# A change to a kernel

A Trainium2 kernel in Tile for eight cores. Each change is traced through the code before it is run; then its result is given, and at the end why.

## The inputs

From the reference program:

~~~python
D_MODEL = 2048
BATCH = 1
SEQ = 256
DEPTH = 2
HEAD_DIM = 128
BLOCK = 128
A_HEADS = D_MODEL // (2 * HEAD_DIM)
DILATED_GROUPS = ((128, 1), (512, 4), (2048, 16))
B_HEADS = D_MODEL // (2 * HEAD_DIM)
MLA_Q_LORA = 512
MLA_KV_LORA = 256
MLA_NOPE = 128
MLA_ROPE = 64
MLA_V = 128
C_HEADS = D_MODEL // HEAD_DIM
PEER_HEADS = 8
PEER_N_KEYS = 128
PEER_N_EXPERTS = PEER_N_KEYS * PEER_N_KEYS
PEER_TOPK = 16
PEER_QUERY_DIM = 256
PEER_HALF = PEER_QUERY_DIM // 2
PEER_CHUNK = 128
ROPE_THETA = 10000.0
LN_EPS = 1e-5
RMS_EPS = 1e-6
NEG_INF = -1e30
DN_ALPHA = (2 * DEPTH) ** 0.25
DN_BETA = (8 * DEPTH) ** -0.25
N_EVEN = (DEPTH + 1) // 2
N_ODD = DEPTH // 2
A_QKV = 3 * A_HEADS * HEAD_DIM
EVEN_IN = A_QKV + MLA_Q_LORA + MLA_KV_LORA + MLA_ROPE
EVEN_MIX = A_HEADS * HEAD_DIM + B_HEADS * MLA_V
ODD_IN = 3 * C_HEADS * HEAD_DIM
ODD_MIX = C_HEADS * HEAD_DIM
kernel_name = "hybrid_dilated_mla_stickbreak_peer_deepnorm"
_drawn_inputs = setup_float32
def setup_float32(seed: int = 0) -> dict:
    key = jax.random.key(0)
    ks = jax.random.split(key, 16)
    f32 = jnp.float32
    def nrm(k, shape, scale):
        return jax.random.normal(k, shape, f32) * scale
    return {
        "x": nrm(ks[0], (BATCH, SEQ, D_MODEL), 1.0),
        "a_w_in": nrm(ks[1], (N_EVEN, D_MODEL, EVEN_IN), D_MODEL ** -0.5),
        "b_q_norm": 1.0 + nrm(ks[2], (N_EVEN, MLA_Q_LORA), 0.01),
        "b_w_q_b": nrm(ks[3], (N_EVEN, MLA_Q_LORA, B_HEADS * (MLA_NOPE + MLA_ROPE)), MLA_Q_LORA ** -0.5),
        "b_kv_norm": 1.0 + nrm(ks[4], (N_EVEN, MLA_KV_LORA), 0.01),
        "b_w_kv_b": nrm(ks[5], (N_EVEN, MLA_KV_LORA, B_HEADS * (MLA_NOPE + MLA_V)), MLA_KV_LORA ** -0.5),
        "ab_w_out": nrm(ks[6], (N_EVEN, EVEN_MIX, D_MODEL), DN_BETA * EVEN_MIX ** -0.5),
        "c_w_in": nrm(ks[7], (N_ODD, D_MODEL, ODD_IN), D_MODEL ** -0.5),
        "c_w_out": nrm(ks[8], (N_ODD, ODD_MIX, D_MODEL), DN_BETA * ODD_MIX ** -0.5),
        "peer_w_query": nrm(ks[9], (DEPTH, D_MODEL, PEER_HEADS * PEER_QUERY_DIM), D_MODEL ** -0.5),
        "peer_sub_keys": nrm(ks[10], (DEPTH, PEER_HEADS, 2, PEER_N_KEYS, PEER_HALF), PEER_HALF ** -0.5),
        "peer_u": nrm(ks[11], (DEPTH, PEER_N_EXPERTS, D_MODEL), D_MODEL ** -0.5),
        "peer_v": nrm(ks[12], (DEPTH, PEER_N_EXPERTS, D_MODEL), DN_BETA),
        "ln_gain": 1.0 + nrm(ks[13], (DEPTH, 2, D_MODEL), 0.01),
        "ln_bias": nrm(ks[14], (DEPTH, 2, D_MODEL), 0.01),
    }
def setup_float32(seed=0):
    import zlib
    import numpy as np
    out = dict(_drawn_inputs(seed))
    spreads = {}
    factors = {'b_q_norm': 5.438, 'b_kv_norm': 4.971}
    for name, (base, spread) in spreads.items():
        noise = np.random.default_rng([zlib.crc32(name.encode()), seed]).standard_normal(out[name].shape)
        drawn = base * np.exp(spread * noise) if base else spread * noise
        out[name] = __import__('jax').numpy.asarray(drawn.astype(out[name].dtype))
    for name, factor in factors.items():
        out[name] = (out[name] * factor).astype(out[name].dtype)
    return out
def setup_inputs():
    return {k: jnp.asarray(v).astype(jnp.bfloat16) for k, v in setup_float32(0).items()}
~~~

## The kernel

This version passes the check below. Parts that the changes do not touch are left out, as marked.

~~~python
import math
from contextlib import ExitStack
import numpy as np
import ml_dtypes
import concourse.bass as bass
from concourse import mybir
BF = mybir.dt.bfloat16
HF = mybir.dt.float16
F32 = mybir.dt.float32
U32 = mybir.dt.uint32
AF = mybir.ActivationFunctionType
OP = mybir.AluOpType
AX = mybir.AxisListType
ALPHA = 4.0 ** 0.25
LN_EPS = 1e-5
RMS_EPS = 1e-6
NEG = -1e30
GROUPS = [list(range(8))]
CORES = ("core_a", "core_b", "hbm")
def input_shard_spec():
    return {
        "b_w_q_b": (None, None, CORES),
        "b_w_kv_b": (None, None, CORES),
        "c_w_out": (None, CORES, None),
        "peer_w_query": (None, None, CORES),
        "peer_sub_keys": (None, CORES, None, None, None),
        "peer_u": (None, CORES, None),
        "peer_v": (None, CORES, None),
    }
def _constants():
    t = np.arange(256)
    def tables(half):
        inv = 10000.0 ** (-np.arange(half, dtype=np.float64) / half)
        ang = (t[:, None].astype(np.float32) * inv[None, :].astype(np.float32)).astype(np.float64)
        return np.cos(ang), np.sin(ang)
    def by_chunk(a):
        return a.reshape(2, 128, -1).transpose(1, 0, 2).reshape(128, -1)
    ca, sa = tables(64)
    cm, sm = tables(32)
# ... lines 40 to 58 left out
LP=[None]
class Weave:
    COLUMN = 0.0665 / 128
    def __init__(self):
        self.now = self.dma = self.end = self.due = 0.0
        self.free = dict.fromkeys(("pe", "dve", "act", "pool"), 0.0)
        self.flags, self.chains = {}, []
        self.writes, self.reads, self.before, self.rings = {}, {}, {}, {}
        self.table = None
    def add(self, gen, prio):
        self.chains.append([prio, 0.0, None, gen])
        self.chains.sort(key=lambda c: c[0])
    def mark(self, name):
        print("MARK %-10s now %.1f -> %.1f" % (name, self.now+8.7, max(self.end,self.due)+8.7))
        self.flags[name] = max(self.end, self.due)
    def mark_at(self, name, t):
        self.flags[name] = t
    def load(self, name, cost):
        self.dma = max(self.dma, self.now + 1.3) + cost
        self.flags[name] = self.dma + 1.9
    @staticmethod
    def _span(ap):
        width = 4 if ap.dtype in (F32, U32) else 2
        lo = ap.offset
        hi = lo + sum(d[0] * (d[1] - 1) for d in list(ap.ap)[1:]) + 1
        return ap.tensor.name, lo * width, hi * width
    def _latest(self, table, ap, eng):
        name, lo, hi = self._span(ap)
        return max((t + (0.13 if e == eng else 0.17) for a, b, t, e in table.get(name, ()) if a < hi and lo < b), default=0.0)
    def _note(self, table, ap, t, eng):
        name, lo, hi = self._span(ap)
        table.setdefault(name, []).append((lo, hi, t, eng))
        del table[name][:-48]
    def slot(self, tag, name, bufs):
        ring = self.rings.setdefault(tag, [])
        ring.append(name)
        if len(ring) > bufs:
            self.before[name] = ring.pop(0)
    def last_use(self, name):
        return max((t for tab in (self.writes, self.reads) for _, _, t, _ in tab.get(name, ())), default=0.0)
    def room(self, tag, bufs):
        ring = self.rings.get(tag, ())
        return self.last_use(ring[0]) + 0.1 if len(ring) >= bufs else 0.0
    def issue(self, eng, op, args, kw):
# ... lines 103 to 136 left out
        self.end = max(self.end, t)
    def sent(self, name, dst, src):
        t = max(self.free["pool"], self._latest(self.writes, src, "pool"))
        self.free["pool"] = t + 0.06
        size = math.prod(dst.shape) * (4 if dst.dtype == F32 else 2)
        self.dma = max(self.dma, t + 0.35) + 1.46 * size / 524288
        self.flags["s_" + name] = t
        self.flags[name] = self.dma + 1.8
        print("MARK SENT_%-10s now %.1f sent %.1f dma %.1f -> %.1f" % (name, self.now+8.7, t+8.7, self.dma+8.7, self.flags[name]+8.7))
        self._note(self.writes, dst, self.dma + 1.8, "dma")
    def _due(self, c):
        t = c[1]
        for n in c[2] or ():
            if isinstance(n, float):
                t = max(t, n)
                continue
            if n not in self.flags:
                return None
            t = max(t, self.flags[n])
        return t
    def run(self):
        while self.chains:
            due = [(self._due(c), c) for c in self.chains]
            ready = [(t, c) for t, c in due if t is not None and t <= self.now]
            if not ready:
                ts = [t for t, c in due if t is not None]
                assert ts, [c[2] for c in self.chains]
                self.now = min(ts)
                continue
            self.due, c = ready[0]
            self.end = 0.0
            try:
                r = next(c[3])
            except StopIteration:
                self.chains.remove(c)
                continue
            self.now = max(self.now, self.free["pe"])
            print("PECE", LP[0], "%.2f" % (self.free["pe"] + 8.7), "0", c[0], c[3].__name__)
            if isinstance(r, tuple):
                c[1], c[2] = max(self.due, self.end), r
                continue
            t = max(self.due, self.end) if r.get("wait", True) else self.now
            c[1], c[2] = t + r.get("lat", 0.0), None
class Timed:
    def __init__(self, engine, weave, key):
        self.engine, self.weave, self.key = engine, weave, key
    def __getattr__(self, op):
        f = getattr(self.engine, op)
        def call(*args, **kw):
            r = f(*args, **kw)
            self.weave.issue(self.key, op, args, kw)
            return r
        return call
class Banks:
    def __init__(self, pool, weave, bufs):
        self.pool, self.weave, self.bufs = pool, weave, bufs
    def tile(self, shape, dtype, name, tag):
        t = self.pool.tile(shape, dtype, name=name, tag=tag)
        self.weave.slot(tag, t.tensor.name, self.bufs)
        return t
def kernel(tc, ins, outs):
    nc = tc.nc
    out = outs[0]
    pid = nc.sync.partition_id()
    const = _constants()
    id_d = nc.inline_tensor(const["id"], name="own_id")
# ... lines 203 to 205 left out
    CH = range(2)
    M = 0.0665
    U = dict
    W = Weave()
    T, V, S, G = (Timed(e, W, k) for e, k in ((nc.tensor, "pe"), (nc.vector, "dve"), (nc.scalar, "act"), (nc.gpsimd, "pool")))
    dep = mybir.DependencyInfo(mybir.DependencyClass.Sync, mybir.DependencyReason.DATA)
    with ExitStack() as es:
        cp = es.enter_context(tc.sbuf_pool(name="cp", bufs=1))
        xp = es.enter_context(tc.sbuf_pool(name="xp", bufs=1))
        utp = es.enter_context(tc.sbuf_pool(name="utp", bufs=16))
        stp = es.enter_context(tc.sbuf_pool(name="stp", bufs=10))
        usp = es.enter_context(tc.sbuf_pool(name="usp", bufs=3))
        bigp = es.enter_context(tc.sbuf_pool(name="bigp", bufs=4))
        pp = es.enter_context(tc.sbuf_pool(name="pp", bufs=1))
        lp = es.enter_context(tc.sbuf_pool(name="lp", bufs=1))
        w0_cm = tc.sbuf_pool(name="w0", bufs=1)
        w0 = w0_cm.__enter__()
        wp = None
        ps_t = Banks(es.enter_context(tc.psum_pool(name="ps_t", bufs=3)), W, 3)
        ps_m = Banks(es.enter_context(tc.psum_pool(name="ps_m", bufs=3)), W, 3)
        ps_s = Banks(es.enter_context(tc.psum_pool(name="ps_s", bufs=2)), W, 2)
        x_f = [xp.tile([128, 1024], F32, name=f"x_f{c}") for c in CH]
        ff = [xp.tile([128, 8, 256], HF, name=f"ff{c}") for c in CH]
        pr = [xp.tile([16, 8, 48], HF, name=f"pr{c}") for c in CH]
        gr = [xp.tile([128, 8, 256], HF, name=f"gr{c}") for c in CH]
        lat_f = [x_f[c][:, 0:832] for c in CH]
        x_all = [x_f[c][:].bitcast(HF).rearrange("p (r k t) -> p k r t", r=8, t=16) for c in CH]
        es.enter_context(tc.manual_schedule())
        last_pe = [None]
        def mm(o_, l_, r_, first, last):
            last_pe[0] = T.matmul(o_, l_, r_, start=first, stop=last)
            LP[0] = last_pe[0].ins.name
            return last_pe[0]
        def mmx(o_, l_, c, k, first, last):
            mm(o_.rearrange("p (r t) -> p r t", t=16), l_, x_all[c][:, k], first, last)
        a_w = ins["a_w_in"]
        idb_t = cp.tile([128, 128], BF, name="idb_t")
        nc.sync.dma_start(out=idb_t[:], in_=id_d[:, :])
        idb = idb_t[:]
        x_nat = []
        def load_x(c):
            t_ = bigp.tile([128, 2048], BF, name="x_nat", tag="big")
            nc.sync.dma_start(out=t_[:], in_=ins["x"][0, c * 128 : (c + 1) * 128, :])
            x_nat.append(t_)
        load_x(0)
        w_lat = utp.tile([128, 16, 104], BF, name="w_lat", tag="ut")
        nc.sync.dma_start(
            out=w_lat[:],
            in_=a_w[0, :, bass.ds(pid * 104 + 3072, 104)].rearrange("(k p) n -> p k n", p=128),
        )
        load_x(1)
        w_a = []
        def load_wa(s, after=None):
            t_ = utp.tile([128, 16, 128], BF, name="w_a", tag="ut")
            d = nc.sync.dma_start(
                out=t_[:],
                in_=a_w[0, :, bass.ds(pid * 128 + 1024 * s, 128)].rearrange("(k p) n -> p k n", p=128),
            )
            w_a.append(t_)
            if after is not None:
                tc.add_manual_dep(d.ins, after.ins.name, dep, reason="the latents go first")
            W.load(f"wa{s}", 2.9)
# ... lines 268 to 270 left out
        W.dma = 7.1
        cl, cd, ct = (cp.tile([128, const[n].shape[1]], F32, name="c_" + n) for n in ("lat", "dil", "late"))
        gains = w0.tile([6, 128], BF, name="gains")
        nc.gpsimd.dma_start(out=gains[0:4, :], in_=ins["b_q_norm"][0].rearrange("(c p) -> c p", p=128))
        nc.gpsimd.dma_start(out=gains[4:6, :], in_=ins["b_kv_norm"][0].rearrange("(c p) -> c p", p=128))
        ln_raw = w0.tile([128, 128], BF, name="ln_raw")
        nc.gpsimd.dma_start(out=ln_raw[0:64, :], in_=ins["ln_gain"].rearrange("l s (k p) -> (l s k) p", p=128))
        nc.gpsimd.dma_start(out=ln_raw[64:128, :], in_=ins["ln_bias"].rearrange("l s (k p) -> (l s k) p", p=128))
        wq_raw = w0.tile([128, 4, 192], BF, name="wq_raw")
        wkv_raw = w0.tile([128, 2, 256], BF, name="wkv_raw")
        x_own = usp.tile([128, 2048], BF, name="x_own", tag="uraw")
        cos_m, sin_m = (cl[:, i * 64 : i * 64 + 64].rearrange("p (c i) -> p c i", c=2) for i in range(2))
        idf_t = cp.tile([128, 128], F32, name="idf_t")
        idh_t = cp.tile([128, 128], HF, name="idh_t")
        idf, idh = idf_t[:], idh_t[:]
        V.tensor_copy(out=idf, in_=idb)
        V.tensor_copy(out=idh, in_=idb)
        mask_b = cl[:, 128:384].bitcast(BF).rearrange("p (c k) -> p c k", c=2)
        cos_a, sin_a = (cd[:, i * 128 : i * 128 + 128].rearrange("p (c i) -> p c i", c=2) for i in range(2))
        mask_a = cd[:, 256:768].rearrange("p (c k) -> p c k", c=2)
        tri = ct[:, 0:128]
        ones_t = cp.tile([128, 128], F32, name="ones_t")
        inv_t = cp.tile([128, 128], F32, name="inv_t")
# ... lines 294 to 296 left out
        iota4 = ct[:, 128:384].bitcast(HF).rearrange("p (n f) -> p n f", f=4)
        mask_c = ct[:, 384:640].bitcast(BF).rearrange("p (c k) -> p c k", c=2)
        half = cp.tile([128, 16], F32, name="half")
        V.memset(half[:], -0.5)
        pm_inv = cp.tile([128, 2], F32, name="pm_inv")
        V.memset(pm_inv[:, 0:1], 1.0 / 2048)
        V.memset(pm_inv[:, 1:2], -1.0 / 2048)
        euler = cp.tile([128, 16], F32, name="euler")
        V.memset(euler[:], math.e)
        cat = [pp.tile([128, 2, 128], HF, name=f"cat{c}") for c in CH]
        gT = cp.tile([128, 6], F32, name="gT")
        lnp = cp.tile([128, 2, 2, 2, 16], F32, name="lnp")
        lat = [w0.tile([128, 104], F32, name=f"lat{c}") for c in CH]
        wqb = utp.tile([128, 4, 192], F32, name="wqb", tag="ut")
        wkvb = utp.tile([128, 2, 256], F32, name="wkvb", tag="ut")
        qkT = w0.tile([128, 2, 256], HF, name="qkT")
        va = w0.tile([128, 2, 128], HF, name="va")
        rs = w0.tile([128, 2, 4], F32, name="rs")
        vb = w0.tile([128, 2, 128], HF, name="vb")
        mT = w0.tile([128, 2, 256], F32, name="mT")
        mR = w0.tile([64, 2, 256], F32, name="mR")
        slots = iter(range(99))
        all_recv = [b[c][:] for c in CH for b in (x_f, ff, pr, gr)]
        cc = es.enter_context(tc.collective(replica_groups=GROUPS, shared_outs=all_recv, sems=27))
        def send(to, dst, src, **pattern):
            W.sent(to, dst, src)
            sem = cc.sems[next(slots)]
            n = cc.remote_dma_broadcast_einops(dst, src, remote_sem=sem, **pattern)
            cc.wait_inc(sem, n, acquire=[dst])
        warm = cp.tile([128, 128], BF, name="warm")
        V.memset(warm[:], 0.0)
        xT = [None, None]
        xn = [None, None]
        hold = {}
        def start():
            for c in CH:
                yield (f"x{c}",)
                xT[c] = bigp.tile([128, 16, 128], BF, name="xT", tag="big")
                for g in range(2):
                    tp = ps_t.tile([128, 8, 128], BF, name="tp", tag="tp")
                    for i in range(8):
                        k = g * 8 + i
                        T.transpose(tp[:, i, :], x_nat[c][:, k * 128 : (k + 1) * 128], idb)
                    eng = V.tensor_copy if g == 0 else S.copy
                    eng(out=xT[c][:, g * 8 : g * 8 + 8, :], in_=tp[:])
                yield U()
                yield ("wlat",)
                pl = ps_m.tile([128, 104], F32, name="pl", tag="mm")
                for k in range(16):
                    mm(pl[:], xT[c][:, k, :], w_lat[:, k, :], k == 0, k == 15)
                hold[c] = V.tensor_copy(out=lat[c][:], in_=pl[:])
                send(f"lat{c}", lat_f[c].rearrange("p (r f) -> p r f", r=8), lat[c][:], repeat="R p f -> S p R f")
                W.mark(f"xT{c}")
                W.mark(f"held{c}")
                yield U()
            yield ("sm0",)
            tpp = ps_t.tile([128, 256], BF, name="tpp", tag="tp")
# ... lines 354 to 357 left out
            for c in range(4):
                if c < 2:
                    V.tensor_scalar(wqb[:, c, :], wq_raw[:, c, :], gT[:, c : c + 1], None, OP.mult)
                else:
                    S.activation(wqb[:, c, :], wq_raw[:, c, :], AF.Copy, scale=gT[:, c : c + 1])
# ... lines 363 to 366 left out
        def own_x():
            yield ("xo",)
            tpo = ps_t.tile([128, 16, 32], BF, name="tpo", tag="tp")
            for k in range(16):
                T.transpose(tpo[:, k, :], x_own[0:32, k * 128 : (k + 1) * 128], idb[0:32, 0:32])
            for c in CH:
                xn[c] = pp.tile([128, 16, 16], F32, name="xn", tag="xn", bufs=4)
                V.tensor_copy(out=xn[c][:], in_=tpo[:, :, c * 16 : c * 16 + 16])
            W.mark("xn")
            yield U()
        def softmax_av(c, z, mask, scale, v_b, dst, z_pe):
            w = 128 * (c + 1)
            s_ = w0.tile([128, 256], F32, name="s_", tag="s_", bufs=2)
            V.scalar_tensor_tensor(s_[:, :w], z, scale, mask[:, c, :w], OP.mult, OP.add)
            st = w0.tile([128, 4], F32, name="st", tag="sst", bufs=4)
            V.tensor_reduce(st[:, 1:2], s_[:, :w], axis=AX.X, op=OP.max, negate=True)
            S.activation(s_[:, :w], s_[:, :w], AF.Exp, bias=st[:, 1:2], scale=1.0, accum_out=st[:, 2:3])
            yield U()
            V.reciprocal(st[:, 3:4], st[:, 2:3])
            pb = w0.tile([128, 256], HF, name="pb", tag="pb", bufs=2)
            V.tensor_scalar(pb[:, :w], s_[:, :w], st[:, 3:4], None, OP.mult)
            yield U()
            tp_ = ps_t.tile([128, 2, 128], HF, name="tpa", tag="tp")
            pT = w0.tile([128, 2, 128], HF, name="pT", tag="pT", bufs=2)
            for kt in range(c + 1):
                T.transpose(tp_[:, kt, :], pb[:, kt * 128 : (kt + 1) * 128], idh)
            V.tensor_copy(out=pT[:, : c + 1], in_=tp_[:, : c + 1])
            yield U()
            po = ps_s.tile([128, 128], F32, name="po", tag="sm")
            for kt in range(c + 1):
                mm(po[:], v_b[:, kt, :], pT[:, kt, :], kt == 0, kt == c)
            S.copy(out=dst, in_=po[:])
            yield U()
        def dilated(c):
            pq = ps_m.tile([128, 2, 128], F32, name="pq", tag="mm")
            qk = w0.tile([128, 2, 2, 64], HF, name="qk", tag="qk", bufs=2)
            for s in range(3):
                yield (f"xT{c}", f"wa{s}") + (("dil0",) if c else ())
                if s == 2:
                    pq = ps_m.tile([128, 1, 128], F32, name="pqv", tag="mm")
# ... lines 407 to 415 left out
                yield ("rope",) + (("A0",) if c else ())
                by_half = lambda t: t.rearrange("p s (h i) -> p (s h) i", h=2)
                cb_ = cos_a[:, c, None, :].to_broadcast([128, 4, 64])
                sb_ = sin_a[:, c, None, :].to_broadcast([128, 4, 64])
                ra = w0.tile([128, 2, 2, 64], F32, name="ra", tag="ra")
                rb = w0.tile([128, 2, 2, 64], F32, name="rb", tag="rb")
                V.tensor_tensor(ra[:].rearrange("p s h i -> p (s h) i"), by_half(pq[:]), cb_, OP.mult)
                V.tensor_tensor(rb[:].rearrange("p s h i -> p (s h) i"), by_half(pq[:]), sb_, OP.mult)
                V.tensor_tensor(qk[:, :, 0, :], ra[:, :, 0, :], rb[:, :, 1, :], OP.subtract)
                V.tensor_tensor(qk[:, :, 1, :], rb[:, :, 0, :], ra[:, :, 1, :], OP.add)
# ... lines 426 to 429 left out
            tq = ps_t.tile([128, 2, 128], HF, name="tq", tag="tp")
            for s in range(2):
                T.transpose(tq[:, s, :], qk[:, s].rearrange("p h i -> p (h i)"), idh)
            S.copy(out=qkT[:, :, c * 128 : (c + 1) * 128], in_=tq[:])
            yield U()
            z = ps_s.tile([128, 256], F32, name="z", tag="sm")
# ... lines 436 to 439 left out
        def latent(c):
            yield (f"lat{c}", "wqb", "cl") + (("mla0",) if c else ())
            latv = lat_f[c]
            latT = bigp.tile([128, 6, 128], F32, name="latT", tag="big")
            for g in range(2):
                tl = ps_m.tile([128, 3, 128], F32, name="tl", tag="mm")
# ... lines 446 to 449 left out
            junk = w0.tile([128, 512], F32, name="junk", tag="junk")
# ... lines 451 to 458 left out
            pq = ps_m.tile([128, 192], F32, name="pq2", tag="mm")
            for i in range(4):
                mm(pq[:], latT[:, i, :], wqb[:, i, :], i == 0, i == 3)
            qk_ = w0.tile([128, 2, 192], F32, name="qk_", tag="qk_", bufs=2)
            S.activation(qk_[:, 0, 0:128], pq[:, 0:128], AF.Copy, scale=rs[:, c, 0:1])
            rr = w0.tile([128, 2, 64], F32, name="rr", tag="rr", bufs=2)
# ... lines 465 to 468 left out
            ra = w0.tile([128, 2, 2, 32], F32, name="rma", tag="rma")
            rb = w0.tile([128, 2, 2, 32], F32, name="rmb", tag="rmb")
            rr4, ra4, rb4 = rr[:].rearrange("p s (h i) -> p (s h) i", h=2), *(a[:].rearrange("p s h i -> p (s h) i") for a in (ra, rb))
            V.tensor_tensor(ra4, rr4, cb_, OP.mult)
            V.tensor_tensor(rb4, rr4, sb_, OP.mult)
            V.tensor_tensor(qk_[:, :, 128:160], ra[:, :, 0, :], rb[:, :, 1, :], OP.subtract)
            V.tensor_tensor(qk_[:, :, 160:192], rb[:, :, 0, :], ra[:, :, 1, :], OP.add)
            yield U(wait=False)
            pk = ps_m.tile([128, 256], F32, name="pk2", tag="mm")
# ... lines 478 to 483 left out
            tn = ps_m.tile([128, 2, 128], F32, name="tn", tag="mm")
            tr = ps_s.tile([128, 2, 128], F32, name="tr", tag="sm")
            for s in range(2):
                T.transpose(tn[:, s, :], qk_[:, s, 0:128], idf)
                T.transpose(tr[0:64, s, :], qk_[:, s, 128:192], idf)
            V.tensor_copy(out=mT[:, :, c * 128 : (c + 1) * 128], in_=tn[:])
            S.copy(out=mR[:, :, c * 128 : (c + 1) * 128], in_=tr[0:64])
            yield U()
            z = ps_s.tile([128, 256], F32, name="z", tag="sm")
# ... lines 493 to 499 left out
        def paced(name, cost, tile_, src):
            if free[0]:
                nc.sync.dma_start(out=tile_, in_=src)
                W.load(name, cost)
                return
            yield (W.dma - 1.7,)
            d = nc.sync.dma_start(out=tile_, in_=src)
            tc.add_manual_dep(d.ins, last_pe[0].ins.name, dep, reason="paced loads")
            W.load(name, cost)
        def load_cols(name, src, store, pool=None, tag="st"):
            v = src.rearrange("(k p) n -> p k n", p=128)
            tiles = []
            for h in range(2):
                tiles.append((pool or stp).tile([128, 8, 256], BF, name="w" + name[0], tag=tag))
                yield from paced(name if h else name + "h", 1.59, tiles[h][:], v[:, h * 8 : h * 8 + 8, :])
            store[name] = lambda k, a=0, b=256: tiles[k // 8][:, k % 8, a:b]
        def load_wo(l):
            wo[l] = []
            for i in range(2):
                wo[l].append(stp.tile([128, 2048], BF, name="w_o", tag="st"))
                src = ins["ab_w_out"][0, bass.ds(pid * 128 + 1024 * i, 128), :] if l == 0 else ins["c_w_out"][0, i * 128 : (i + 1) * 128, :]
                yield from paced(f"wo{l}" if i else f"wo{l}h", 1.59, wo[l][i][:], src)
        def load_wq(l):
            yield from load_cols(f"q{l}", ins["peer_w_query"][l], wgt)
            skT[l] = lp.tile([128, 2, 128], BF, name="skr", tag="skr", bufs=2)
            yield from paced(f"wq{l}", 0.4, skT[l][:], ins["peer_sub_keys"][l, 0].rearrange("s n k -> n s k"))
        raws = {}
        bias_row, spread, eight = [], [], []
        def load_u(l, e):
            pool, tag = (utp, "ut") if e < 4 or l and 7 <= e < 11 else (stp, "st") if 7 <= e < 11 else (usp, "uraw")
            raws[l, e] = pool.tile([128, 2048], BF, name="uraw", tag=tag)
            yield from paced(f"u{l}_{e}", 1.59, raws[l, e][:], ins["peer_u"][l, e * 128 : (e + 1) * 128, :])
        def load_v(l, j8):
            src = ins["peer_v"][l, :, j8 * 256 : (j8 + 1) * 256]
            yield from load_cols(f"v{l}_{j8}", src, wgt, *(() if j8 < 4 else (utp, "ut")))
        def load_wc(s_):
            yield from load_cols(f"c{s_}", ins["c_w_in"][0, :, bass.ds(pid * 256 + 2048 * s_, 256)], wgt)
        def loads():
            nc.sync.dma_start(out=cl[:], in_=lat_d[:, :])
            W.load("cl", 0.6)
            nc.sync.dma_start(out=wq_raw[:], in_=ins["b_w_q_b"][0].rearrange("(c p) n -> p c n", p=128))
            nc.sync.dma_start(out=wkv_raw[:], in_=ins["b_w_kv_b"][0].rearrange("(c p) n -> p c n", p=128))
            W.load("sm0", 1.5)
            yield ("held0",)
            load_wa(0, hold[0])
            yield ("held1",)
            load_wa(1, hold[1])
            nc.sync.dma_start(out=cd[:, 0:256], in_=dil_d[:, 0:256])
            W.load("rope", 0.4)
            load_wa(2)
            nc.sync.dma_start(out=cd[:, 256:768], in_=dil_d[:, 256:768])
            W.load("dil", 0.8)
            yield from load_u(0, 0)
            yield from load_wo(0)
            for c in CH:
                nc.sync.dma_start(out=x_own[c * 16 : c * 16 + 16, :], in_=ins["x"][0, bass.ds(pid * 16 + c * 128, 16), :])
            W.load("xo", 0.4)
            yield from load_u(0, 1)
            nc.sync.dma_start(out=ct[:], in_=late_d[:, :])
            W.load("late", 1.0)
            yield from load_u(0, 2)
# ... lines 561 to 579 left out
                        yield from load_wq(l)
                    if e == 8 and l == 0:
                        yield ("s_x00_0",)
                    if e == 6 and l == 0:
                        yield ("xn",)
                    if l and e >= 12:
                        yield ("in1_1",)
                        yield from load_v(1, e - 12)
                    if not l and e >= 12:
                        yield from load_v(0, e - 12)
                    turn = {11: 4, 12: 5, 13: 6, 14: 11, 15: 12}.get(e, -1)
                    if turn >= 0:
                        yield (f"tu{l}_{turn}",)
                    yield from load_u(l, e)
            yield ("H1_10",)
            bias_row.append(lp.tile([128, 256], BF, name="bias_row", tag="bias_row"))
            src = ins["ln_bias"][1, 1:2, :].rearrange("o (a n) -> o a n", n=256)
            nc.sync.dma_start(out=bias_row[0][:], in_=src.to_broadcast([16, 8, 256]))
            for c in CH:
                spread.append(stp.tile([128, 2, 8, 128], HF, name="spread", tag="st"))
                G.memset(spread[c][:], 0.0)
            eight.append(lp.tile([16, 128], F32, name="eight", tag="eight"))
            V.tensor_copy(out=eight[0][:].rearrange("t (s a) -> t s a", a=8), in_=idf[0:16, 0:16, None].to_broadcast([16, 16, 8]))
            W.load("brow", 0.3)
            for j8 in range(4, 8):
                yield from load_v(1, j8)
        def mix_out(c, l):
            part = bigp.tile([128, 8, 16, 16], HF, name="part", tag="big")
            pk = part[:].rearrange("p s k t -> p k s t")
            for g in range(4):
                po = ps_m.tile([128, 4, 128], F32, name="py", tag="mm")
                for kk in range(4):
                    k = g * 4 + kk
                    for i in range(2):
                        mm(po[:, kk, :], wo[l][i][:, k * 128 : (k + 1) * 128], cat[c][:, i, :], i == 0, i == 1)
                eng = S.copy if W.free["act"] + 0.48 < W.free["dve"] + 0.6 else V.tensor_copy
                eng(out=pk[:, g * 4 : g * 4 + 4], in_=po[:].rearrange("p k (s t) -> p k s t", t=16))
                if g == 3:
                    send(f"mix{l}_{c}", ff[c][:], part[:].rearrange("p s k t -> p s (k t)"), rearrange="R p S f -> S p R f")
                yield U(wait=g == 3)
            yield (f"mix{l}_{c}",)
        def layer_norm(c, l, which):
            yq = lp.tile([128, 2, 16, 16], F32, name="yq", tag="yq", bufs=2)
            fl = lambda a: a.rearrange("p k t -> p (k t)")
            last = (l, which) == (1, 1)
            on_pe = (l, which, c) in ((0, 0, 0), (1, 1, 1))
            rd = lp.tile([128, 2, 2, 16], F32, name="rd", tag="rd", bufs=2)
            if on_pe:
                parts = [slice(0, 8), slice(8, 16)]
                for h, ks in enumerate(parts):
                    if last:
                        yield (f"ff1_1{h}",)
                    hs = slice(h * 128, h * 128 + 128)
                    pf = ps_s.tile([128, 128], F32, name="pf", tag="sm")
                    for r in range(8):
                        mm(pf[:], idh, ff[c][:, r, hs], r == 0, r == 7)
                    V.scalar_tensor_tensor(fl(yq[:, 0])[:, hs], fl(xn[c][:])[:, hs], ALPHA, pf[:], OP.mult, OP.add)
                    V.tensor_tensor(fl(yq[:, 1])[:, hs], fl(yq[:, 0])[:, hs], fl(yq[:, 0])[:, hs], OP.mult)
                    V.tensor_reduce(rd[:, h], yq[:, :, ks].rearrange("p q k t -> p q t k"), axis=AX.X, op=OP.add)
                    if h == 0:
                        yield U(wait=False)
            else:
                parts = [slice(0, 16)]
                f_ = ff[c]
                V.tensor_tensor(f_[:, 0:4], f_[:, 0:4], f_[:, 4:8], OP.add)
                V.tensor_tensor(f_[:, 0:2], f_[:, 0:2], f_[:, 2:4], OP.add)
                V.tensor_tensor(fl(yq[:, 1]), f_[:, 0], f_[:, 1], OP.add)
                V.scalar_tensor_tensor(fl(yq[:, 0]), fl(xn[c][:]), ALPHA, fl(yq[:, 1]), OP.mult, OP.add)
                V.tensor_tensor(fl(yq[:, 1]), fl(yq[:, 0]), fl(yq[:, 0]), OP.mult)
                V.tensor_reduce(rd[:, 0], yq[:].rearrange("p q k t -> p q t k"), axis=AX.X, op=OP.add)
            yield U()
            pst = ps_s.tile([128, 32], F32, name="pst", tag="sm")
            def stat(o_, l_, r_):
                for h in range(len(parts)):
                    mm(o_, l_(h), r_(h), h == 0, h == len(parts) - 1)
            stat(pst[0:16, 16:18], lambda h: rd[:, h, 0, :], lambda h: pm_inv[:])
            stat(pst[0:16, 18:19], lambda h: rd[:, h, 1, :], lambda h: pm_inv[:, 0:1])
            stat(pst[:, 0:16], lambda h: inv, lambda h: rd[:, h, 0, :])
            ms = lp.tile([16, 4], F32, name="ms", tag="ms", bufs=2)
            yc = lp.tile([128, 16, 16], F32, name="yc", tag="yc", bufs=2)
            gain = lnp[:, 0, l, which, :, None].to_broadcast([128, 16, 16])
            mean = pst[:, None, 0:16].to_broadcast([128, 16, 16])
            V.tensor_scalar(ms[:, 2:3], pst[0:16, 16:17], pst[0:16, 17:18], pst[0:16, 18:19], OP.mult, OP.add)
            if last:
                G.tensor_scalar(ms[:, 2:3], ms[:, 2:3], 0.0, LN_EPS, OP.max, OP.add)
            else:
                V.tensor_scalar(ms[:, 2:3], ms[:, 2:3], 0.0, LN_EPS, OP.max, OP.add)
            G.tensor_tensor(ms[:, 3:4], ms[:, 2:3], half[0:16, 0:1], OP.pow)
            V.tensor_tensor(yc[:], yq[:, 0], mean, OP.subtract)
            if not last:
                V.tensor_tensor(yc[:], yc[:], gain, OP.mult)
                yield U()
                msg = lp.tile([128, 16, 16], HF, name="msg", tag="msg", bufs=2)
                pbc = ps_s.tile([128, 16], F32, name="pbc", tag="sm")
                mm(pbc[:], ms[:, 3:4].to_broadcast([16, 128]), idf[0:16, 0:16], True, True)
                bias = lnp[:, 1, l, which, :, None].to_broadcast([128, 16, 16])
                V.tensor_tensor(yc[:], yc[:], pbc[:, None, :].to_broadcast([128, 16, 16]), OP.mult)
                V.tensor_tensor(msg[:], yc[:], bias, OP.add)
                send(f"x{l}{which}_{c}", x_f[c][:].bitcast(HF).rearrange("p (r f) -> p r f", r=8), fl(msg[:]), repeat="R p f -> S p R f")
                xn[c] = pp.tile([128, 16, 16], F32, name="xn", tag="xn", bufs=4)
                V.tensor_tensor(xn[c][:], yc[:], bias, OP.add)
                yield U()
                yield (f"x{l}{which}_{c}",)
                return
            split = lambda a: a.rearrange("p (a b) t -> p b a t", b=2)
            for b in range(2):
                sp_ = spread[c][:, b]
                diag = bass.AP(sp_.tensor, sp_.offset, [list(sp_.ap)[0], [129, 8], [8, 16]])
                V.tensor_tensor(diag, split(yc[:])[:, b], split(gain)[:, b], OP.mult)
            yield U()
            ob = lp.tile([128, 256], BF, name="ob", tag="msg", bufs=2)
            pr_ = ps_s.tile([128, 1], F32, name="pbc", tag="sm")
            for b in range(2):
                cols = slice(b * 128, b * 128 + 128)
                to_ = ps_t.tile([128, 128], F32, name="tout", tag="tp")
                for a in range(8):
                    mm(to_[:], spread[c][:, b, a, :], idh, a == 0, a == 7)
                if b == 0:
                    mm(pr_[:], eight[0][:], ms[:, 3:4], True, True)
                V.scalar_tensor_tensor(ob[:, cols], to_[:], pr_[:], bias_row[0][:, cols], OP.mult, OP.add)
            dst = x_f[c][:].bitcast(BF).rearrange("p (r n) -> p r n", r=8)
            send(f"o{c}", dst, ob[:], repeat="R p f -> S p R f")
            nc.sync.dma_start(out=out[0, c * 128 : (c + 1) * 128, :].rearrange("(r t) (a n) -> (t a) r n", r=8, n=256), in_=dst)
            yield U()
            W.mark(f"out{c}")
        def route(l, c):
            yield (f"wq{l}", "skT" + str(l))
            pq = ps_m.tile([128, 2, 128], F32, name="pqq", tag="mm")
            for h in range(2):
                for k in range(16):
                    mmx(pq[:, h, :], wgt[f"q{l}"](k, h * 128, (h + 1) * 128), c, k, k == 0, k == 15)
            qT = wp.tile([128, 2, 128], HF, name="qT", tag="qT")
            S.copy(out=qT[:], in_=pq[:])
            W.mark(f"route{l}_{c}")
            yield U()
            s = wp.tile([128, 2, 128], F32, name="sc", tag="sc")
            psc = ps_s.tile([128, 2, 128], F32, name="psc", tag="sm")
            for h in range(2):
# ... lines 718 to 720 left out
            v = wp.tile([128, 2, 16], F32, name="v16", tag="v16", bufs=2)
            ix = wp.tile([128, 2, 16], U32, name="ix", tag="ix", bufs=2)
            cand = wp.tile([128, 16, 16], F32, name="cand", tag="cand", bufs=1)
            ts = wp.tile([128, 16], F32, name="ts", tag="ts", bufs=2)
            sel = wp.tile([128, 16], U32, name="sel", tag="sel", bufs=2)
            def top16(*jobs):
                alts = [wp.tile([128, n], F32, name="alt", tag=f"alt{n}", bufs=len(jobs)) for _, _, _, n in jobs]
                for vals, _, src, _ in jobs:
                    V.max(vals[:, 0:8], src)
                yield U()
                for vals, idx, src, _ in jobs:
                    V.max_index(idx[:, 0:8], vals[:, 0:8], src)
                for alt, (vals, _, src, _) in zip(alts, jobs):
                    V.match_replace(alt[:], vals[:, 0:8], src, -3.0e38)
                yield U()
                for alt, (vals, _, _, _) in zip(alts, jobs):
# ... lines 737 to 741 left out
            yield U()
            V.tensor_tensor(cand[:], v[:, 0, :, None].to_broadcast([128, 16, 16]), v[:, 1, None, :].to_broadcast([128, 16, 16]), OP.add)
            yield from top16((ts, sel, cand[:].rearrange("p a b -> p (a b)"), 256))
            msg = wp.tile([128, 3, 16], HF, name="pmsg", tag="pmsg", bufs=2)
            sm = wp.tile([128, 2], F32, name="smx", tag="smx", bufs=2)
            ex = wp.tile([128, 16], F32, name="ex", tag="ex", bufs=2)
# ... lines 748 to 750 left out
            ab = wp.tile([128, 2, 16], U32, name="ab", tag="ab", bufs=2)
            V.tensor_scalar(ab[:, 0], sel[:], 4, None, OP.logical_shift_right)
            V.tensor_scalar(ab[:, 1], sel[:], 15, None, OP.bitwise_and)
            abf = wp.tile([128, 2, 16], HF, name="abf", tag="abf", bufs=2)
            V.tensor_copy(out=abf[:], in_=ab[:])
            ixf = wp.tile([128, 2, 16], HF, name="ixf", tag="ixf", bufs=2)
            V.tensor_copy(out=ixf[:], in_=ix[:])
            iot = iota4[:, 0:16, 0]
            for d_ in range(2):
                oh = wp.tile([128, 16, 16], HF, name="oh", tag="oh", bufs=2)
                V.tensor_tensor(oh[:], abf[:, d_, :, None].to_broadcast([128, 16, 16]), iot[:, None, :].to_broadcast([128, 16, 16]), OP.is_equal)
                V.tensor_tensor(oh[:], oh[:], ixf[:, d_, None, :].to_broadcast([128, 16, 16]), OP.mult)
                with nc.allow_low_precision("one nonzero term, an integer below 128"):
                    V.tensor_reduce(msg[:, d_, :], oh[:], axis=AX.X, op=OP.add)
                yield U()
            yield U()
            V.reduce_sum(sm[:, 0:1], ex[:], axis=AX.X)
            V.reciprocal(sm[:, 1:2], sm[:, 0:1])
            V.tensor_scalar(msg[:, 2, :], ex[:], sm[:, 1:2], None, OP.mult)
            send(f"pr{l}_{c}", pr[c][:], msg[:].rearrange("p d j -> p (d j)"), rearrange="R (S t) f -> S t R f")
            yield U()
        hb = [None, None]
        def gate(l, c):
            yield (f"pr{l}_{c}",) + ((f"g{l}_0",) if c else ())
            prc = wp.tile([16, 3, 8, 16], HF, name="prc", tag="prc")
            V.tensor_copy(out=prc[:], in_=pr[c][:].rearrange("p r (d j) -> p d r j", d=3))
            yield U()
            tp_ = ps_t.tile([128, 3, 16], HF, name="tpr", tag="tp")
            for d_ in range(3):
                T.transpose(tp_[:, d_, :], prc[:, d_].rearrange("p r j -> p (r j)"), idh[0:16, 0:16])
            tri_ = wp.tile([128, 3, 4, 4], HF, name="prT", tag="prT", bufs=2)
            V.tensor_copy(out=tri_[:].rearrange("p d a f -> p d (a f)"), in_=tp_[:])
            yield U()
            ohs = []
            spread = lambda d_: tri_[:, d_, :, None, :].to_broadcast([128, 4, 128, 4])
            for d_ in range(2):
                oh = wp.tile([128, 4, 128, 4], HF, name="ohd", tag=f"ohd{d_}")
                V.tensor_tensor(oh[:], spread(d_), iota4[:, None, :, :].to_broadcast([128, 4, 128, 4]), OP.is_equal)
                yield U()
                if d_ == 0:
                    V.tensor_tensor(oh[:], oh[:], spread(2), OP.mult)
                    yield U()
                ohs.append(oh)
            gp = bigp.tile([128, 8, 16, 16], HF, name="gp", tag="big")
            for q in range(4):
                pg = ps_m.tile([128, 4, 128], F32, name="pg", tag="mm")
                for t in range(4):
                    mm(pg[:, t, :], ohs[1][:, q, :, t], ohs[0][:, q, :, t], True, True)
                dst = gp[:, :, :, q * 4 : q * 4 + 4].rearrange("p s i t -> p t s i")
                eng = S.copy if q % 2 else V.tensor_copy
                eng(out=dst, in_=pg[:].rearrange("p t (s i) -> p t s i", s=8))
                if q == 3:
                    send(f"gr{l}_{c}", gr[c][:], gp[:].rearrange("p s i t -> p s (i t)"), rearrange="R p S f -> S p R f")
                yield U(wait=q == 3)
            for h in range(2):
                yield (f"H{l}_{c}{h}", f"gr{l}_{c}")
                hv = hb[c][:, h * 8 : h * 8 + 8, :].rearrange("p i (r t) -> p r i t", t=16)
                gv = gr[c][:].rearrange("p r (i t) -> p r i t", t=16)[:, :, h * 8 : h * 8 + 8]
                V.tensor_tensor(hv, hv, gv, OP.mult)
                yield U()
            W.mark(f"g{l}_{c}")
        uts = {}
        def transpose_u(l):
            yield ("H0_11",) if l else ("A0",)
            for e in range(16):
# ... lines 816 to 820 left out
                uts[l, e] = utp.tile([128, 16, 128], BF, name="ut", tag="ut")
                for h in range(2):
                    yield (W.room("tp", 3),)
                    tp_ = ps_t.tile([128, 8, 128], BF, name="tu", tag="tp")
                    for i in range(8):
# ... lines 826 to 833 left out
        def keys_T(l):
            yield (f"wq{l}",)
            tp_ = ps_t.tile([128, 2, 128], BF, name="tsk", tag="tp")
            for h in range(2):
                T.transpose(tp_[:, h, :], skT[l][:, h, :], idb)
            skT[l] = lp.tile([128, 2, 128], BF, name="skT", tag="skT", bufs=2)
            V.tensor_copy(out=skT[l][:], in_=tp_[:])
            W.mark(f"skT{l}")
            yield U()
        def experts(l, c):
            yield (f"x{l}0_{c}",)
            hb[c] = bigp.tile([128, 16, 128], HF, name="hb", tag="big")
            for e in range(16):
                yield (f"tu{l}_{e}",)
                ph = ps_m.tile([128, 128], F32, name="ph", tag="mm")
# ... lines 849 to 855 left out
            part = bigp.tile([128, 8, 16, 16], HF, name="part", tag="big")
            for k in range(16):
                if k % 2 == 0:
                    yield (f"v{l}_{k // 2}",) + (("H1_11",) if (l, c, k) == (1, 0, 8) else ())
                pv = ps_m.tile([128, 128], F32, name="pv", tag="mm")
# ... lines 861 to 877 left out
        def in_proj(c):
            pv, pq = None, None
            for i in range(6):
                yield (f"c{i // 2}",)
                if i % 4 == 0:
                    po = ps_m.tile([128, 4, 128], F32, name="pqc", tag="mm")
# ... lines 884 to 886 left out
                if i == 3:
                    qk2[c] = wp.tile([128, 4, 128], HF, name="qk2", tag="qk2", bufs=2)
                    V.tensor_copy(out=qk2[c][:], in_=pq[:])
                if i == 5:
                    vT = wp.tile([128, 2, 128], HF, name="vT", tag="vT")
                    S.copy(out=vT[:], in_=pv[:, 0:2])
                yield U(wait=i == 5)
            tv = ps_t.tile([128, 2, 128], HF, name="tv", tag="tp")
# ... lines 895 to 898 left out
        def stick(c):
            nk = c + 1
            zm = wp.tile([128, 2, 2, 128], F32, name="zm", tag="zm")
            sp = wp.tile([128, 2, 2, 128], F32, name="sp", tag="sp")
            pz = ps_s.tile([128, 2, 2, 128], F32, name="pz", tag="sm")
# ... lines 904 to 911 left out
            pc = ps_s.tile([128, 2, 2, 128], F32, name="pc", tag="sm")
# ... lines 913 to 918 left out
            at = wp.tile([128, 2, 2, 128], HF, name="at", tag="at")
            S.activation(at[:, :nk], zm[:, :nk], AF.Exp)
            yield U()
            po = ps_s.tile([128, 2, 128], F32, name="po", tag="sm")
# ... lines 923 to 944 left out
        def swap():
            nonlocal wp
            yield ("A0", "A1", "B0", "B1", "xn")
            w0_cm.__exit__(None, None, None)
            wp = es.enter_context(tc.sbuf_pool(name="wp", bufs=1, reuse_waits="tile"))
            v2[0] = wp.tile([128, 2, 256], HF, name="v2")
            W.mark("begun")
# ... lines 952 to 966 left out
        def bulk(c):
            for l in range(2):
                yield from experts(l, c)
        def bulk_u():
            for l in range(2):
                yield from transpose_u(l)
        def keep_warm(until, pool=ps_s, tag="sm", gap=0.11):
            while until not in W.flags:
                pw = pool.tile([128, 128], F32, name="pw", tag=tag)
                mm(pw[:], warm[:], warm[:], True, True)
                W.free["pe"] += gap
                yield U(wait=False)
        def keep_warm_last():
            yield ("V1_1",)
            yield from keep_warm("out1", ps_m, "mm", 0.05)
# ... lines 982 to 988 left out
~~~

## The check

Each version is built for the chip and then run in the instruction-level simulator with its race detector on. The run must end, and the outputs must be finite and agree with the reference within bounds. A version can fail by a data race, a semaphore race, a deadlock, NaN or inf, wrong values, a read of memory that it has not written, or a refusal by the build. The simulator fills memory that was never written with NaN and refuses most reads of bytes that still belong to an earlier tile. Tile gives a tile its slot at its first write; tiles of one tag take their slots in the order in which the code first writes them, while other ready work may be reordered; a deadlock over slots is found when the kernel is built.

## Change 1, to the kernel above

~~~diff
--- before.py
+++ after.py
@@ -317,7 +317,7 @@
         mR = w0.tile([64, 2, 256], F32, name="mR")
         slots = iter(range(99))
         all_recv = [b[c][:] for c in CH for b in (x_f, ff, pr, gr)]
-        cc = es.enter_context(tc.collective(replica_groups=GROUPS, shared_outs=all_recv, sems=27))
+        cc = es.enter_context(tc.collective(replica_groups=GROUPS, shared_outs=all_recv, sems=29))
         def send(to, dst, src, **pattern):
             W.sent(to, dst, src)
             sem = cc.sems[next(slots)]
@@ -592,14 +592,14 @@
                         yield (f"tu{l}_{turn}",)
                     yield from load_u(l, e)
             yield ("H1_10",)
-            bias_row.append(lp.tile([128, 256], BF, name="bias_row", tag="bias_row"))
-            src = ins["ln_bias"][1, 1:2, :].rearrange("o (a n) -> o a n", n=256)
-            nc.sync.dma_start(out=bias_row[0][:], in_=src.to_broadcast([16, 8, 256]))
-            for c in CH:
-                spread.append(stp.tile([128, 2, 8, 128], HF, name="spread", tag="st"))
-                G.memset(spread[c][:], 0.0)
-            eight.append(lp.tile([16, 128], F32, name="eight", tag="eight"))
-            V.tensor_copy(out=eight[0][:].rearrange("t (s a) -> t s a", a=8), in_=idf[0:16, 0:16, None].to_broadcast([16, 16, 8]))
+            bias_row.append(stp.tile([64, 512], BF, name="bias_row", tag="st"))
+            src = ins["ln_bias"][1, 1:2, :].rearrange("o (a n) -> o a n", n=512)
+            nc.sync.dma_start(out=bias_row[0][:], in_=src.to_broadcast([16, 4, 512]))
+            sp_ = stp.tile([128, 2, 2, 2, 4, 64], HF, name="spread", tag="st")
+            G.memset(sp_[:], 0.0)
+            spread.extend(sp_[:, c] for c in CH)
+            eight.append(lp.tile([16, 64], F32, name="eight", tag="eight"))
+            V.tensor_copy(out=eight[0][:].rearrange("t (s a) -> t s a", a=4), in_=idf[0:16, 0:16, None].to_broadcast([16, 16, 4]))
             W.load("brow", 0.3)
             for j8 in range(4, 8):
                 yield from load_v(1, j8)
@@ -628,7 +628,7 @@
                 parts = [slice(0, 8), slice(8, 16)]
                 for h, ks in enumerate(parts):
                     if last:
-                        yield (f"ff1_1{h}",)
+                        yield (f"ff1_1{h}", "V1_1")
                     hs = slice(h * 128, h * 128 + 128)
                     pf = ps_s.tile([128, 128], F32, name="pf", tag="sm")
                     for r in range(8):
@@ -681,25 +681,28 @@
                 yield U()
                 yield (f"x{l}{which}_{c}",)
                 return
-            split = lambda a: a.rearrange("p (a b) t -> p b a t", b=2)
-            for b in range(2):
-                sp_ = spread[c][:, b]
-                diag = bass.AP(sp_.tensor, sp_.offset, [list(sp_.ap)[0], [129, 8], [8, 16]])
-                V.tensor_tensor(diag, split(yc[:])[:, b], split(gain)[:, b], OP.mult)
-            yield U()
-            ob = lp.tile([128, 256], BF, name="ob", tag="msg", bufs=2)
-            pr_ = ps_s.tile([128, 1], F32, name="pbc", tag="sm")
-            for b in range(2):
-                cols = slice(b * 128, b * 128 + 128)
-                to_ = ps_t.tile([128, 128], F32, name="tout", tag="tp")
-                for a in range(8):
-                    mm(to_[:], spread[c][:, b, a, :], idh, a == 0, a == 7)
-                if b == 0:
+            split = lambda a: a.rearrange("p (a h b) t -> p h b a t", h=2, b=2)
+            for h in range(2):
+                sp_ = spread[c][:, h]
+                dims = list(sp_.ap)
+                diag = bass.AP(sp_.tensor, sp_.offset, [dims[0], [256, 2], [65, 4], [4, 16]])
+                V.tensor_tensor(diag, split(yc[:])[:, h], split(gain)[:, h], OP.mult)
+            yield U()
+            yield ("V1_1",)
+            pr_ = ps_s.tile([64, 1], F32, name="pbc", tag="sm")
+            for h in range(2):
+                to_ = ps_t.tile([64, 256], F32, name="tout", tag="tp")
+                for b in range(2):
+                    for a in range(4):
+                        mm(to_[:, b * 128 : b * 128 + 128], spread[c][:, h, b, a, :], idh, a == 0, a == 3)
+                if h == 0:
                     mm(pr_[:], eight[0][:], ms[:, 3:4], True, True)
-                V.scalar_tensor_tensor(ob[:, cols], to_[:], pr_[:], bias_row[0][:, cols], OP.mult, OP.add)
-            dst = x_f[c][:].bitcast(BF).rearrange("p (r n) -> p r n", r=8)
-            send(f"o{c}", dst, ob[:], repeat="R p f -> S p R f")
-            nc.sync.dma_start(out=out[0, c * 128 : (c + 1) * 128, :].rearrange("(r t) (a n) -> (t a) r n", r=8, n=256), in_=dst)
+                ob = lp.tile([64, 256], BF, name="ob", tag="msg", bufs=2)
+                V.scalar_tensor_tensor(ob[:], to_[:], pr_[:], bias_row[0][:, h * 256 : h * 256 + 256], OP.mult, OP.add)
+                dst = x_f[c][h * 64 : h * 64 + 64].bitcast(BF).rearrange("p (r n) -> p r n", r=8)
+                send(f"o{c}{h}", dst, ob[:], repeat="R p f -> S p R f")
+                rows = out[0, c * 128 : (c + 1) * 128, :].rearrange("(r t) (a h n) -> (t a) h r n", r=8, h=2, n=256)
+                nc.sync.dma_start(out=rows[:, h], in_=dst)
             yield U()
             W.mark(f"out{c}")
         def route(l, c):
~~~

### Trace

1. Hunks in order.
 - `sems=27` becomes `sems=29`: the semaphores that `send` takes by `next(slots)`.
 - `loads`: `bias_row` moves from `lp` to `stp` tag `st`, now [64,512] BF. The two `spread` tiles become one [128,2,2,2,4,64] HF tile, and `spread` holds two APs of it. `eight` shrinks to [16,64].
 - `layer_norm`, PE branch: the last norm's yield also waits for `V1_1`.
 - `layer_norm` tail: each chunk is finished in halves h, with a new `diag`, `to_` [64,256] in tag `tp`, `pr_` [64,1] in tag `sm`, two `ob` [64,256] in tag `msg`, two sends `o{c}{h}` into halves of `x_f[c]`'s partitions, and two stores. A `yield ("V1_1",)` is added.

2. Does the semaphore count fit? The printed sends are: `lat` 2, `mix` 2·2=4, `x00`, `x01` and `x10` for two chunks 6, `pr` 4, `gr` 4, and `o` 2, which make 22. The old total of 27 leaves 5 for the unprinted `experts`. The names `ff1_10` and `ff1_11` show that (1,1) is sent in two parts; three single sends for the other (l,c) pairs give 5. With `o` now 2·2=4 the total is 29, so the last index is 28, inside 29. The part inside `experts` is inferred, but the delta of +2 against +2 is exact.

3. Does `diag` land where the matmul reads it? `spread[c]` has shape [128,2,2,4,64], element steps h 512, b 256, a 64, column 1. `spread[c][:, h]` keeps the c and h parts in `sp_.offset`. The pattern `[256, 2], [65, 4], [4, 16]` writes b·256 + a·65 + t·4, which is block (b,a), column 4t+a. The first is 0; a middle one, b=0, a=2, t=7, is 158 = 2·64+30, column 30 = 4·7+2; the last is 256+195+60=511, inside the half's 512 elements. The inputs `split(yc[:])[:, h]` have shape p,b,a,t = [128,2,4,16], equal to the output. `k = (a h b)` is 4a+2h+b. Three free dims are used, the rank that the one-hot `tensor_tensor` in `gate` already has. `gain` keeps a step of 0 in t, and its k dim has step 1, so the split is regular. This agrees.

4. Are the off-diagonal zeros written? `G.memset(sp_[:], 0.0)` covers all 2·2·2·4·64=2048 elements before any diag write, and Tile orders the writes and PE reads on the one tile. A question is the rank: `sp_[:]` has five free dims, where the Trainium skill describes an operand as a 4-D layout. The dims are fully contiguous (steps 1024, 512, 256, 64, 1), so they fold to one run of 2048. Whether the builder folds them is not visible here; the printed code has no memset of that many dims. This stays as a risk of a build refusal.

5. Does the output algebra hold? For h, b the four matmuls over a sum `spread[p, 4t+a]` against `idh`. Output row m=4t+a, column b·128+p, holds the value of k=4a+2h+b at feature p. The feature number is (4a+2h+b)·128+p = a·512+h·256+(b·128+p). The store's `(t a) h r n` with n=256 has the same split, and t step 2048 with a step 512, count 4, merges to one step of 512 over 64 rows. `rows[:, h]` is [64,8,256], as is `dst`. The bias is `ln_bias` viewed [1,4,512], broadcast to 16·4=64 rows in the order t, a; the slice `h * 256 : h * 256 + 256` is the right column range. `eight` repeats each t four times, so `pr_` row 4t+a is `ms[t,3]`. Values agree.

6. PSUM: `to_` is 256 fp32, 1 KiB, one bank. Both b groups use it, but b=0 finishes its a=3 before b=1 starts. The Trainium skill says that a `first_mm` clears bits, not data, over the bank and quadrants, so b=0's finished sums remain and no open group is harmed. `pr_` has its own tile in `sm`, hence another bank. The VectorE instruction reads one PSUM tensor, a PSUM pointer scalar and an SBUF tensor; the skill excludes pointer scalars from the one-PSUM-tensor limit. `ob` and `bias_row` both cover partitions 0–63, all written.

7. Do `st` slots stall the sync queue? `bias_row` takes 1024 B and `spread` 4096 B, within the tag's 4096 B. Two slots were taken here before, and two are taken now. The eight `v1_0`..`v1_3` tiles precede them, so the ten slots hold those plus two. The two needed slots are those of tiles older than the `v` tiles, among them `u1_7`..`u1_10`, whose readers are the transposes. The load of e=15 is gated by `tu1_12`, so those transposes have already been issued on PE before the `bias_row` DMA. The later `load_v(1, 4..7)` uses `ut` and sits behind this DMA, but nothing that frees the two slots waits for it. No cycle. `spread` and `bias_row` have no later `st` successor in the printed lines.

8. Do the new waits resolve? `V1_1` already has a waiter, `keep_warm_last`. It must be marked outside the printed lines, in `experts(1, 1)` by its name. `bulk(c)` runs `experts` as generators apart from the norm, and `experts(1,1)` waits on `x10_1`, loads and gates, none of which needs chunk 0's final norm. Chunk 0 pausing after its diag writes therefore cannot hold `V1_1`. While paused it still needs `ms`; `yq`, `yc`, `ms` and `rd` have two buffers each, and the other user is chunk 1's one last norm, so both fit. Its `pst` has been read already. Chunk 1's pair `(f"ff1_1{h}", "V1_1")` only delays.

9. Ring of `ob`: four allocations in two `msg` slots. Chunk 0 takes both; chunk 1's h=0 overwrites the slot that `o00` is sent from. Could the DVE write beat the DMA read? The send takes `ob[:]` as its source, and the tile's release depends on all its accessors, so the write must wait for that read. The same tag carried twelve-odd kilobytes less traffic earlier — correction: it carried six `msg` tiles in two slots, with the same send form. The gap here is shorter, so this rests on tracking rather than time. Could that wait hang? The source read of `o00` needs only its own DMA, issued before.

10. Can a remote half overwrite `x_f` that a peer still reads? `o{c}{h}` is sent after the norm has read `ff[c]` from every peer. A peer's `ff1_c` message follows its down-projection, thus its `route` and `experts` reads of `x_all[c]`. That holds for both halves; chunk 1 has both `ff1_10` and `ff1_11` before its sends. The two halves are partitions 0–63 and 64–127, with a semaphore each, and `cc.wait_inc(sem, n, acquire=[dst])` covers the half which its store then reads. A store of half 0 never overlaps the arrival of half 1.

11. Is the shifted destination legal? For h=1 the source sits on partitions 0–63 and the destination on 64–127. It is a DMA, and the `pr` send already gathers source partitions 16S+t into partitions 0–15. `x_f[c][64:128]` bitcast to BF is [64,2048], split to [64,8,256]. DMA dims beyond the first stay inside a partition. No check on a nonzero destination start is visible.

12. Flag names: `o0` and `o1` vanish from the flags. No printed line waits for them; `out{c}` is still marked once, so `keep_warm_last` ends.

13. Weighing: the index algebra, semaphore count, banks, slots and cross-core order all close. The riskiest new access is the write of `o{c}1` into `x_f[c][64:128]`, closed by `acquire=[dst]` on that half and by the receipt of `ff` before it. What remains open is the five-dim memset and the builder's treatment of the shifted send, either of which would be a refusal at build. The forecast is a pass.

Verdict before the run: it passes the check (chance of passing: 77 in 100).

### Result

The version passed the check.

## Why change 1 passed

A near version failed with a data race:

~~~text
concourse.bass_interp.WorkerRaceCondition: Worker process crashed during simulation: 1 (exit code 1), 2 (exit code 1), 3 (exit code 1), 4 (exit code 1), 5 (exit code -15), 6 (exit code 1), 7 (exit code -9)
Worker 1 raised bass_rust.RaceCondition: Multi-core race on ff0_134: prior op issued by core 0, current op issued by core 5 (detected on core 0)
WRITE(ff0_134) without proper synchronization with prior op READ(ff0_134) which is core 0 DVE instruction #350, but this WRITE is only synchronized with core 0 DVE instructions through #347.
[cut]
~~~

From that version to this one:

~~~diff
--- before.py
+++ after.py
@@ -700,5 +700,5 @@
                 ob = lp.tile([64, 256], BF, name="ob", tag="msg", bufs=2)
                 V.scalar_tensor_tensor(ob[:], to_[:], pr_[:], bias_row[0][:, h * 256 : h * 256 + 256], OP.mult, OP.add)
-                dst = ff[c][0:64].bitcast(BF) if h else x_f[c][0:64].bitcast(BF).rearrange("p (r n) -> p r n", r=8)
+                dst = x_f[c][h * 64 : h * 64 + 64].bitcast(BF).rearrange("p (r n) -> p r n", r=8)
                 send(f"o{c}{h}", dst, ob[:], repeat="R p f -> S p R f")
                 rows = out[0, c * 128 : (c + 1) * 128, :].rearrange("(r t) (a h n) -> (t a) h r n", r=8, h=2, n=256)
~~~

The risk sits in where the halves of the output land. Peers push `o{c}{h}` into this core's memory, and a peer can do so as soon as it has finished its own last norm. So the destination must be bytes whose last reads here are ordered before every peer's push.

`dst = x_f[c][h * 64 : h * 64 + 64]` keeps that. The last readers of `x_f[c]` as `x_all[c]` are this core's matmuls (route, and presumably `experts`, partly left out). This core's `ff1` message comes after them, and a peer's last norm needs that message before it can send `o`.

The near version put half 1 into `ff[c][0:64].bitcast(BF)`. `ff[c]` is what the last norm itself reads: for c=0 the DVE adds `V.tensor_tensor(f_[:, 0:4], f_[:, 0:4], f_[:, 4:8], OP.add)` and its followers. No message that this core sends after those reads is one that a peer's push must wait for: its own `o00` leaves after them, but `cc.wait_inc` makes a peer's later accesses to the acquired bytes wait for the count, and the peer's push of `o01` touches none of those bytes. The run says so: core 5's WRITE to `ff0_134` meets core 0's DVE READ #350, while it is synchronized only through #347. Likely #350 is one of those adds; the message does not print the instruction. The rule comes from the code and the message: a remote write needs a message sent after the reader, one that the peer's push must wait for.

On a chip. No chip run of this version is shown, and a pass in the simulator leaves that open.

The trace in hindsight. The forecast was right. Step 10 decided it: it asks whether a peer's half can overwrite `x_f` still being read, and orders the push behind the `ff1` message.

Two steps say something false. Step 9's "The same tag carried twelve-odd kilobytes less traffic earlier" has no count behind it, and the step itself withdraws it. Its correction, "it carried six `msg` tiles", holds for the six non-final norms; the `ob` tiles of the final norms, two before and four now, share the tag. Step 7 counts `u1_7`..`u1_10` among the older `st` tiles, which is false: in `load_u` the condition `e < 4 or l and 7 <= e < 11` puts them in `utp`, tag `ut`, so their transposes do not show that the two `st` slots are free.

Steps 2, 7, 8 and 10 rested partly on left-out lines of `experts` and `loads`. The result settles the doubts over the memset with five free dims and the send from partitions 0–63 to 64–127: the build took both and the values agreed in the simulator.

To carry over. When a remote push gets a new destination, find the last local read of those bytes and the message this core sends after that read which the sender must have received; a buffer read by the very step that precedes the push has none.
